# A change to a kernel

A Trainium2 kernel in raw Bass. Each change is traced through the code before it is run; then its result is given, and at the end why.

## The inputs

From the reference program:

~~~python
D_MODEL = 1024
BATCH = 1
SEQ = 512
DEPTH = 1
HEAD_DIM = 64
NSA_HEADS = 8
NSA_KV_GROUPS = 2
NSA_GROUP_SIZE = NSA_HEADS // NSA_KV_GROUPS
CMP_BLOCK = 32
CMP_STRIDE = 16
CMP_HIDDEN = 128
SEL_BLOCK = 64
SEL_TOP_N = 16
WINDOW = 512
Q_BLOCK = 128
FORCE_BONUS = 1.0e4
ROPE_THETA = 500000.0
ROPE_DIM = HEAD_DIM // 4
SGU_GROUPS = 4
SGU_CHUNK = 128
SGU_WIDTH = 512
SGU_GROUP_DIM = SGU_WIDTH // SGU_GROUPS
FFN_HIDDEN = -(-(8 * D_MODEL) // (3 * 256)) * 256
Q_WIDTH = NSA_HEADS * HEAD_DIM
KV_WIDTH = NSA_KV_GROUPS * HEAD_DIM
NSA_GATE_WIDTH = 3 * NSA_HEADS
MERGE_GATE_WIDTH = 2 * D_MODEL
IN_PROJ_WIDTH = Q_WIDTH + 6 * KV_WIDTH + NSA_GATE_WIDTH + 2 * SGU_WIDTH + MERGE_GATE_WIDTH
DEEPNORM_ALPHA = (2.0 * DEPTH) ** 0.25
DEEPNORM_BETA = (8.0 * DEPTH) ** -0.25
LN_EPS = 1e-5
NEG_INF = -1e30
kernel_name = "nsa_gmlp_hybrid_deepnorm"
~~~

The reference program's inputs, by name, type and shape:

~~~text
x: float32 [1, 512, 1024]
positions: int32 [1, 512]
w_in: float32 [1, 1024, 4376]
pe_ck: float32 [1, 32, 64]
w_ck1: float32 [1, 2048, 128]
w_ck2: float32 [1, 128, 64]
pe_cv: float32 [1, 32, 64]
w_cv1: float32 [1, 2048, 128]
w_cv2: float32 [1, 128, 64]
ln_sgu_g: float32 [1, 512]
ln_sgu_b: float32 [1, 512]
w_spatial: float32 [1, 4, 128, 128]
b_spatial: float32 [1, 4, 128]
w_branch_nsa: float32 [1, 512, 1024]
w_branch_sgu: float32 [1, 512, 1024]
w_out: float32 [1, 1024, 1024]
ln1_g: float32 [1, 1024]
ln1_b: float32 [1, 1024]
w_ffn_gate: float32 [1, 1024, 2816]
w_ffn_up: float32 [1, 1024, 2816]
w_ffn_down: float32 [1, 2816, 1024]
ln2_g: float32 [1, 1024]
ln2_b: float32 [1, 1024]
~~~

## The kernel

This version passes the check below. Parts that the changes do not touch are left out, as marked.

~~~python
def build_layer(nc, T):
    import math
    from contextlib import ExitStack
    import numpy as np
    import concourse.bass as bass
    from concourse import mybir
    fp32 = mybir.dt.float32
    f32r = mybir.dt.float32r
    i32 = mybir.dt.int32
    ALU = mybir.AluOpType
    ACT = mybir.ActivationFunctionType
    AX = mybir.AxisListType
    ds = bass.ds
    P = 128
    SEQ, D = T["x"].shape[1:]
    MT = SEQ // P
# ... lines 17 to 24 left out
    F = T["w_ffn_gate"].shape[2]
    FT = F // P
# ... lines 27 to 29 left out
    ALPHA = 2.0 ** 0.25
# ... lines 31 to 39 left out
    U_FILL0 = 14
    N_MERGE = 2 * D // 256
    U_BRANCH = U_FILL0 + N_MERGE - 2
    U_OUT = U_BRANCH + 4
    U_FFN = U_OUT + 4
    U_DOWN = U_FFN + FT
# ... lines 46 to 51 stand in the diff
    FILL_FIRST = 2
    x_d = T["x"][0].rearrange("(m p) c -> p m c", p=P)
    out_d = T["out"][0].rearrange("(m p) c -> p m c", p=P)
    x_t_d = T["x_t"].rearrange("(k p) s -> p k s", p=P)
    w_in_d = T["w_in"][0].rearrange("(k p) n -> p k n", p=P)
    ck1_d = T["w_ck1"][0].rearrange("(j p) h -> p j h", p=P)
# ... lines 58 to 63 left out
    down_d = T["w_ffn_down"][0].rearrange("(f p) n -> p f n", p=P)
# ... lines 65 to 72 left out
    with ExitStack() as ctx:
        def sb(name, shape, dt, scope=ctx):
            return scope.enter_context(nc.sbuf_tensor(name, shape, dt))
        def sem(name):
            return ctx.enter_context(nc.semaphore(name))
        stage0 = sb("stage0", [P, 2048], fp32)
        lent = ExitStack()
        stage1 = sb("stage1", [P, 2048], fp32, lent)
        lent.close()
        vs = sb("vs", [P, 2048], f32r)
        stage = (stage0, stage1)
        wh = sb("wh", [P, 2, 2048], f32r)
# ... lines 85 to 90 stand in the diff
        first = ExitStack()
        prob = sb("prob", [P, 2, G, SEQ], fp32, first)
        pcmp = sb("pcmp", [P, G, MT, PAIRS, NB], fp32, first)
        pth = sb("pth", [P, 1152], f32r, first)
        ptl = sb("ptl", [P, 1152], f32r, first)
        arena = sb("arena", [P, 10240], fp32, first)
        oth = sb("oth", [P, PAIRS, SEQ], f32r, first)
        otl = sb("otl", [P, PAIRS, SEQ], f32r, first)
        sgu_norm = ExitStack()
        ln_g = sb("ln_g", [P, SG], fp32, sgu_norm)
        ln_b = sb("ln_b", [P, SG], fp32, sgu_norm)
        sgu_norm.close()
        vz_pc = sb("vz_pc", [P, 1024], f32r, first)
        sgu_mix = ExitStack()
        wsp = sb("wsp", [P, 4, P], fp32, sgu_mix)
        wth = sb("wth", [P, 4, P], f32r, sgu_mix)
        sgu_mix.close()
        obot = sb("obot", [P, PAIRS, P], fp32, first)
        otop = sb("otop", [P, PAIRS, P], fp32, first)
        wtl = sb("wtl", [P, 4, P], f32r, first)
        bsp = sb("bsp", [P, 4], fp32, first)
        cbias = sb("cbias", [P, MT, NB], fp32, first)
# ... lines 113 to 135 left out
        hid_sg = sb("hid_sg", [P, 2, SEQ], fp32, second)
        y = sb("y", [P, MT, D], fp32, second)
        lng = sb("lng", [P, 2, D], fp32, second)
        lnb = sb("lnb", [P, 2, D], fp32, second)
# ... lines 140 to 143 left out
        mix = sb("mix", [P, 4, 512], fp32, second)
# ... lines 145 to 153 left out
        fact = sb("fact", [P, FT, SEQ], fp32, second)
# ... lines 155 to 199 left out
        late_h, late_l = ath[:, 0:2048], atl[:, 0:2048]
        def raw_quads(b, ks, f):
            return stage[b][:, :].rearrange("p (k n) -> p k n", k=8)[:, ks, P * f:P * f + P]
        K0, K1, K01 = slice(0, 4), slice(4, 8), slice(0, 8)
# ... lines 204 to 206 left out
        def spare_quad(t):
            return t[:, 1, 1536:2048]
        def h_quad(t, ks, half):
            return t[:, ks, 256 * half:256 * half + 256]
        def t_quad(t, q):
            return t[:, 2 * q:2 * q + 2, :].rearrange("p a b -> p (a b)").rearrange("p (k c) -> p k c", c=256)
        def t_raw_quad(q):
# ... lines 214 to 220 stand in the diff
            return t[slot][:, :] if t is stage else t[:, slot, :]
        def w4(t, slot, n=512):
            return ring(t, slot)[:, 0:4 * n].rearrange("p (k n) -> p k n", k=4)
        def w8(t, slot):
            return ring(t, slot).rearrange("p (k n) -> p k n", k=8)
        def w2d(t, slot):
            return ring(t, slot).rearrange("p (f n) -> p f n", f=2)
        def w16(t, slot):
            return ring(t, slot).rearrange("p (j h) -> p j h", j=16)
# ... lines 230 to 236 left out
        def late_count(u, slot):
            return 16 * (u - slot) + LATE[slot]
        w_arrived = [sem("w_arrived0"), sem("w_arrived1")]
        w_hi, w_lo, w_used = sem("w_hi"), sem("w_lo"), sem("w_used")
# ... lines 241 to 282 left out
        ht_done, ht_hi, ht_lo = sem("ht_done"), sem("ht_hi"), sem("ht_lo")
        ffn_half, silu_ok, fact_ok = sem("ffn_half"), sem("silu_ok"), sem("fact_ok")
        t_raw, t_hi, t_lo = sem("t_raw"), sem("t_hi"), sem("t_lo")
        mix_s1, mix_s2, mix_s3, mix_s4 = [sem(f"mix_s{k}") for k in range(1, 5)]
        quad_hi, quad_lo = sem("quad_hi"), sem("quad_lo")
        prod_done, prod_copy, prod_read, sum_ok = sem("prod_done"), sem("prod_copy"), sem("prod_read"), sem("sum_ok")
# ... lines 289 to 294 stand in the diff
            sem("end_out"))
        stored = sem("stored")
        block = ctx.enter_context(nc.Block())
        STEPS = [(qt, g, pr, br) for qt in TILE_ORDER for g in range(G) for pr in range(2) for br in range(3)]
        N_STEPS = len(STEPS)
        SOFT_STEPS = [a for a in range(N_STEPS) if STEPS[a][3] < 2]
        SOFT = {a: s for s, a in enumerate(SOFT_STEPS)}
        PT_BANKS = [0 if br == 2 else (qt + 2) // 2 for qt, g, pr, br in STEPS]
        PAIRED = [qt < 2 and br < 2 for qt, g, pr, br in STEPS]
        S_BEFORE = [sum(br == 0 or br == 1 and not PAIRED[j] for j, (_, _, _, br) in enumerate(STEPS[:a + 1]))
                    for a in range(N_STEPS)]
        def score_cols(i):
            n = P * (STEPS[i][0] + 1)
            at = n if PAIRED[i] and STEPS[i][3] == 1 else 0
            return slice(at, at + n)
# ... lines 310 to 319 left out
        for v in range(N_FILL - 1):
            end = next(i for i in range(N_STEPS + 3) if fills_done(i + 1) >= 2 * v + 2)
# ... lines 322 to 335 left out
        def _(sp):
            def load(u, slot, parts, lo=None):
                sp.wait_ge(w_lo, u - 1 if lo is None else lo)
                for dst, src in parts:
                    sp.dma_start(dst, src).then_inc(w_arrived[slot], 16)
# ... lines 341 to 347 left out
            for k in range(KD):
                sp.dma_start(x_sb[:, k, :], x_t_d[:, k, :]).then_inc(x_arrived[k], 16)
                sp.dma_start(w4(stage, k // 4)[:, k % 4, :], w_in_d[:, k, C_Q:C_Q + 512]).then_inc(q_arrived[k], 16)
# ... lines 351 to 356 left out
            for dst, src in smalls:
                sp.dma_start(dst, src, allow_slow_non_contiguous=True).then_inc(small_arrived, 16)
# ... lines 359 to 371 left out
            load(U_MERGE1, 1, rows8(w_in_d, 1, C_MERGE + 256))
            for v in range(N_FILL):
                u = U_FILL0 + v
                load(u, 0, rows8(w_in_d, 0, C_MERGE + 256 * (2 + v)), u if v else None)
            def nsa_rows(col):
                s = w4(stage, 0)
                return [(s[DH * g:DH * g + DH, :, :], nsa_d[g][:, :, ds(col, 512)]) for g in range(G)]
            load(U_BRANCH, 0, nsa_rows(0), U_BRANCH)
            sp.wait_ge(pv_done, N_STEPS)
            load(U_BRANCH + 1, 1, rows4(sgu_d, 1, 0, 0, 512))
            load(U_BRANCH + 2, 0, nsa_rows(512))
            load(U_BRANCH + 3, 1, rows4(sgu_d, 1, 0, 512, 512))
            sp.wait_ge(o_end, PAIRS)
            sp.dma_start(y[:, :, :], x_d).then_inc(x2_arrived, 16)
            with sp.Fori(0, 2) as c:
                for kh in range(2):
                    load(2 * c + U_OUT + kh, kh, rows4(wout_d, kh, kh, 512 * c, 512))
            sp.wait_ge(mg_lo, KD)
            for i, (g_, b_) in enumerate((("ln1_g", "ln1_b"), ("ln2_g", "ln2_b"))):
                sp.dma_start(lng[:, i, :], as_rows(T[g_][0])).then_inc(ln_arrived, 16)
                sp.dma_start(lnb[:, i, :], as_rows(T[b_][0])).then_inc(ln_arrived, 16)
# ... lines 393 to 406 stand in the diff
                sp.dma_start(out_d[:, m, :], y[:, m, :]).then_inc(stored, 16)
            m = MT - 1
            for half in range(2):
                c = slice(512 * half, 512 + 256 * half)
                sp.wait_ge(h_ok[half], MT + m + 1)
                sp.dma_start(out_d[:, m, c], y[:, m, c]).then_inc(stored, 16)
            sp.wait_ge(stored, 16 * (MT + 2))
        @block.gpsimd
        def _(pool):
# ... lines 416 to 450 left out
            def rotate(src, dst, heads):
# ... lines 452 to 455 left out
                pool.tensor_tensor(t[0], x1, cs, ALU.mult).then_inc(pool_step, 1)
                pool.tensor_tensor(t[1], x2, sn, ALU.mult).then_inc(pool_step, 1)
                pool.tensor_tensor(t[2], x2, cs, ALU.mult).then_inc(pool_step, 1)
                pool.tensor_tensor(t[3], x1, sn, ALU.mult).then_inc(pool_step, 1)
# ... lines 460 to 478 left out
            pool.tensor_tensor(k[..., HALF:2 * HALF], t[2], t[3], ALU.add).then_inc(roped, 1)
            pool.wait_ge(small_arrived, 160)
            for c, tok in ((0, tok_k), (1, tok_v)):
                step(pool.memset(flat[:, c, :, :, NCB:NB], 0.0))
                pool.wait_ge(tok, 4)
# ... lines 484 to 492 left out
                pool.tensor_tensor(flatl[:, c, :], src, flath[:, c, :].bitcast(fp32),
                                   ALU.subtract).then_inc(flat_ok, 1)
            pool.wait_ge(vln_ok, MT)
            pool.memset(vz_pc[:, :].bitcast(fp32), 0.0).then_inc(vz_zero, 1)
            pool.wait_ge(w_lo, U_MERGE1 + 1)
            for br, v in ((0, kva[:, :, 3 * P:4 * P]), (1, kvb[:, :, P:2 * P])):
                for g in range(G):
                    src = v[:, :, DH * g:DH * g + DH]
                    hi = v_t[:, br, :, g, g, :]
                    step(pool.tensor_copy(hi, src))
                    pool.tensor_tensor(v_t[:, br, :, g, 1 - g, :], src, hi.bitcast(fp32),
                                       ALU.subtract).then_inc(vs_ok, 1)
            for i in range(N_STEPS + 3):
                if i - 1 in SOFT:
# ... lines 507 to 512 left out
                    pool.tensor_scalar(prob[:, a % 2, 1, 0:n], prob[:, a % 2, 1, 0:n], rinv[:, a % 2, 1:2],
                                       gates[:, qt, g, 2 * pr + 1, 1 + br:2 + br], ALU.mult,
                                       ALU.mult).then_inc(p_ok[1], 1)
# ... lines 516 to 555 left out
        def _(act):
            def split(u, slot, n=2048):
                came, count = arrived(u)
                act.wait_ge(w_arrived[came], count)
                act.wait_ge(w_used, u - 1)
                act.copy(wh[:, slot, 0:n], stage[came][:, 0:n]).then_inc(w_hi, 1)
            def late_split(u, slot):
                act.wait_ge(w_arrived[slot], 16 * (u - slot) + LATE[slot])
                act.wait_ge(w_used, u - 1)
                act.copy(wh[:, slot, :], stage[slot][:, :]).then_inc(w_hi, 1)
            def hi(dst, src):
                return act.copy(dst, src)
# ... lines 568 to 602 left out
            def operand_hi(t):
                act.wait_ge(tr_done, t + 1)
                bank = ps[:, 4 + t % 4, :]
# ... lines 606 to 743 left out
            with act.Fori(0, 2) as c:
                late_split(2 * c + U_BRANCH + 2, 0)
                for f in range(4):
                    act.wait_ge(mg_ok, 4 * c + f + 1)
                    act.copy(xh[:, ds(4 * c + f, 1), :], merge[:, ds(4 * c + f, 1), :]).then_inc(mg_hi, 1)
                late_split(2 * c + U_BRANCH + 3, 1)
            def split_to(dst, u, slot, used):
                act.wait_ge(w_arrived[slot], arrived(u)[1])
                act.wait_ge(w_used, used)
                act.copy(dst, stage[slot][:, :]).then_inc(w_hi, 1)
# ... lines 754 to 765 left out
            act.wait_ge(w_arrived[1], arrived(U_FFN + 1)[1])
            act.mul(second_l[:, :], stage[1][:, :], -1.0).then_inc(second_neg, 1)
            hi(second_h[:, :], stage[1][:, :]).then_inc(w_hi, 1)
# ... lines 769 to 777 left out
            def t_hi_of(k, q):
                act.wait_ge(t_raw, k + 1)
                hi(t_quad(xh, q), t_raw_quad(q)).then_inc(t_hi, 1)
            def silu_rows(i):
                u = 2 * i + U_FFN
                for f in range(2):
                    if f == 0:
                        act.wait_ge(ffn_half, 2 * i + 1)
                    else:
                        act.wait_ge(w_used, u + 1)
                    act.activation(hid_sg[:, f, :], ps[:, f, :], ACT.Silu).then_inc(silu_ok, 1)
# ... lines 789 to 793 left out
            act.wait_ge(fact_ok, 2)
            silu_rows(1)
            def mix_hi(n, pair):
# ... lines 797 to 799 left out
                hi(quads(wh, 2 + 2 * pair, 2), quads(mix, 2 * pair, 2)).then_inc(quad_hi, 1)
            def raw_hi(n, b):
                act.wait_ge(w_arrived[b], late_count(n + U_SEVEN, b))
                hi(quads(wh, 0, 2), raw_quads(b, K01, 0)).then_inc(quad_hi, 1)
            def last_hi(n, b):
                act.wait_ge(w_used, n + U_SEVEN)
                hi(quads(wh, 6), raw_quads(b, K1, 1)).then_inc(w_hi, 1)
            def prod_out(n):
                act.wait_ge(prod_done, 5 * n + 1)
                act.copy(part_sum[:, 0, :], ps[:, 0, 0:256]).then_inc(prod_copy, 1)
            def silu_sums(n, f):
                act.wait_ge(sum_ok, 2 * n + f + 1)
                act.activation(hid_sg[:, f, :], hid_sg[:, f, :], ACT.Silu).then_inc(silu_ok, 1)
# ... lines 813 to 830 left out
            act.wait_ge(w_used, U_SEVEN - 1)
            raw_hi(0, 0)
            mix_hi(0, 0)
            act.wait_ge(w_used, U_SEVEN)
            mix_hi(0, 1)
            last_hi(0, 0)
            hi(spare_quad(wh), fact[:, 0, :]).then_inc(tile0_hi, 1)
            seven(0, 0, begin=True)
            seven(1, 1)
            with act.Fori(1, N_SEVEN // 2 - 1) as j:
# ... lines 841 to 843 left out
            def tiles_hi(j, slot):
                act.copy(ah[:, slot, :, :], fact[:, ds(2 * j, 2), :]).then_inc(a_hi, 1)
            n = N_SEVEN - 1
            act.wait_ge(w_arrived[0], late_count(U_DOWN, 0))
            act.wait_ge(prod_read, 4 * n - 2)
            prod_out(n)
            act.wait_ge(prod_done, 5 * n + 2)
            hi(wh[:, 0, 0:1024], stage[0][:, 0:1024]).then_inc(quad_hi, 1)
            act.wait_ge(prod_done, 5 * n + 3)
            hi(wh[:, 0, 1024:2048], stage[0][:, 1024:2048]).then_inc(w_hi, 1)
            hi(ah[:, 0, 1, :], fact[:, 1, :]).then_inc(a_hi, 1)
            act.wait_ge(tile0_used, 1)
# ... lines 856 to 871 stand in the diff
            act.mul(mix[:, 1, 0:256], lng[:, 1, c], mv[:, MT - 1, 0:1]).then_inc(end_shift, 1)
            act.wait_ge(end_root, 1)
            act.wait_ge(end_mid, 1)
            act.mul(mix[:, 2, 0:256], mix[:, 0, 0:256], nrm[:, MT - 1, 3:4]).then_inc(end_scaled, 1)
            act.wait_ge(end_out, 1)
            act.dma_start(out_d[:, MT - 1, c], y[:, MT - 1, c]).then_inc(stored, 16)
        @block.vector
        def _(dve):
            step = Steps(dve, dve_step)
            def split(u, slot, n=2048):
                dve.wait_ge(w_hi, u + 1)
                dve.tensor_tensor(wl[:, slot, 0:n], stage[slot][:, 0:n], wh[:, slot, 0:n].bitcast(fp32),
                                  ALU.subtract).then_inc(w_lo, 1)
            def fill_split(u):
                dve.wait_ge(w_hi, u + 1)
                dve.tensor_tensor(wl[:, u % 2, :], stage[0][:, :], wh[:, u % 2, :].bitcast(fp32),
                                  ALU.subtract).then_inc(w_lo, 1)
            def lo(dst, src, h):
                return dve.tensor_tensor(dst, src, h.bitcast(fp32), ALU.subtract)
            def q_lo(k):
                if k % 4 < 3:
                    dve.wait_ge(quarter_hi, 3 * (k // 4) + k % 4 + 1)
                else:
                    dve.wait_ge(w_hi, k // 4 + 1)
                lo(w4(wl, k // 4)[:, k % 4, :], w4(stage, k // 4)[:, k % 4, :], w4(wh, k // 4)[:, k % 4, :]).then_inc(
                    quarter_lo if k % 4 < 3 else w_lo, 1)
            for k in range(KD):
                dve.wait_ge(xt_hi, k + 1)
                lo(xl[:, k, :], x_sb[:, k, :], xh[:, k, :]).then_inc(xt_lo, 1)
                q_lo(k)
            def chunk(u, c, dst, n, n_next=2048, both=True):
                split(u + 2, 0, n_next)
                dve.wait_ge(rows_done, 3 * c + 2)
                dve.tensor_copy(dst[:, 1, :], ps[:, 1, 0:n]).then_inc(raw_dve, 1)
                dve.wait_ge(w_used, u + 2)
                dve.tensor_copy(dst[:, 3, :], ps[:, 3, 0:n]).then_inc(raw_dve, 1)
# ... lines 908 to 918 left out
            def operand_lo(t):
                bank = ps[:, 4 + t % 4, :]
                if t < 4:
                    dve.wait_ge(op_hi, 4 * (t - 1))
                    for shifted in range(2):
                        for g in range(G):
                            of, to = rows_of(g), rows_of(g ^ shifted)
                            lo(k_t(atl, t - 2, g)[to, :], bank[of, :], k_t(ath, t - 2, g)[of, :]).then_inc(op_lo, 1)
                else:
                    for h in range(2):
# ... lines 929 to 931 left out
                        dve.scalar_tensor_tensor(out=q[other, :], in0=bank[r, :], scalar=-SCALE,
                                                 in1=q[r, :].bitcast(fp32), op0=ALU.mult,
                                                 op1=ALU.subtract).then_inc(op_lo, 1)
# ... lines 935 to 941 left out
            lo(w2l[:, :, :], w2[:, :, :], w2h[:, :, :]).then_inc(w2_lo, 1)
# ... lines 943 to 945 left out
            dve.wait_ge(w_used, U_U + 2)
            dve.tensor_copy(u_raw[:, 3, :], ps[:, 3, :]).then_inc(raw_dve, 1)
            dve.wait_ge(part_hi, 1)
            lo(wl[:, 1, 0:1024], stage[1][:, 0:1024], wh[:, 1, 0:1024]).then_inc(part_lo, 1)
            dve.wait_ge(w_hi, U_MERGE0 + 1)
            lo(wl[:, 1, 1024:2048], stage[1][:, 1024:2048], wh[:, 1, 1024:2048]).then_inc(w_lo, 1)
# ... lines 952 to 955 left out
            dve.tensor_scalar(vrs[:, 0, :], vmv[:, :, 1], EPS, None, ALU.add).then_inc(vsq_in, 1)
# ... lines 957 to 963 left out
            def normalise_v(tiles):
                for m in tiles:
                    step(dve.scalar_tensor_tensor(out=v_raw[:, m, :], in0=v_raw[:, m, :], scalar=vmv[:, m, 0:1],
                                                  in1=ln_g[:, :], op0=ALU.subtract, op1=ALU.mult))
                    dve.scalar_tensor_tensor(out=v_raw[:, m, :], in0=v_raw[:, m, :], scalar=vrs[:, 3, m:m + 1],
                                             in1=ln_b[:, :], op0=ALU.mult, op1=ALU.add).then_inc(vln_ok, 1)
            def hidden_lo(c):
                dve.wait_ge(hid_hi, c + 1)
                src = ps[:, 2 + c, 256:256 + G * NB]
                if c == 0:
                    lo(hidl[:, :], src, hidh[:, :]).then_inc(hid_lo, 1)
                else:
                    lo(hvl[:, :, :, :], each_head(src), hvh[:, :, :, :]).then_inc(hid_lo, 1)
            split(U_CV, 0)
            dve.wait_ge(wt_hi, 1)
            lo(wtl[:, :, :], wsp[:, :, :], wth[:, :, :]).then_inc(wt_lo, 1)
# ... lines 980 to 1132 left out
            def split_to(dst, src_h, u, slot):
                dve.wait_ge(w_hi, u + 1)
                lo(dst, stage[slot][:, :], src_h).then_inc(w_lo, 1)
            def moments(m, half):
                return dve.bn_stats(stat[:, m, half, :], y[:, m, 512 * half:512 * half + 512])
            def add_rows(m, half, bank):
                ym = y[:, m, 512 * half:512 * half + 512]
                return dve.scalar_tensor_tensor(out=ym, in0=ym, scalar=ALPHA, in1=ps[:, bank, :], op0=ALU.mult,
                                                op1=ALU.add)
# ... lines 1142 to 1151 left out
            def norm(k):
# ... lines 1153 to 1170 left out
                end = dve.scalar_tensor_tensor(out=t, in0=t, scalar=1.5, in1=r, op0=ALU.add, op1=ALU.mult)
# ... lines 1172 to 1238 left out
            for k, q in enumerate((0, 2, 1, 3)):
                dve.wait_ge(t_hi, k + 1)
                lo(t_quad(xl, q), t_raw_quad(q), t_quad(xh, q)).then_inc(t_lo, 1)
            def mix_second(n, b):
                dve.wait_ge(mix_s1, n + 1)
                dve.tensor_tensor(quads(mix, 1), quads(mix, 0), raw_quads(b, K0, 0), ALU.subtract).then_inc(mix_s2, 1)
            def mix_fourth(n, b):
                dve.wait_ge(mix_s2, n + 1)
                dve.tensor_tensor(quads(mix, 2), raw_quads(b, K1, 0), quads(mix, 1), ALU.subtract).then_inc(mix_s4, 1)
            def raw_lo(n, b):
                dve.wait_ge(quad_hi, 3 * n + 1)
                lo(quads(wl, 0, 2), raw_quads(b, K01, 0), quads(wh, 0, 2)).then_inc(quad_lo, 1)
            def mix_lo(n, pair):
                dve.wait_ge(quad_hi, 3 * n + 2 + pair)
                lo(quads(wl, 2 + 2 * pair, 2), quads(mix, 2 * pair, 2), quads(wh, 2 + 2 * pair, 2)).then_inc(quad_lo, 1)
            def last_lo(n, b):
                dve.wait_ge(w_hi, n + U_SEVEN + 1)
                lo(quads(wl, 6), raw_quads(b, K1, 1), quads(wh, 6)).then_inc(w_lo, 1)
# ... lines 1257 to 1261 left out
            first, shared = part_sum[:, 0:1, :], part_sum[:, 1:2, :]
            def sum_11(n, b):
                if b == 0:
                    dve.wait_ge(fact_ok, n + 4)
                dve.wait_ge(prod_copy, n + 1)
                dve.wait_ge(prod_done, 5 * n + 2)
                dve.tensor_tensor(tile_half(n, b, 0, 0), first, prod(1), ALU.add).then_inc(prod_read, 1)
            def sums_shared(n, b, begin=False):
# ... lines 1270 to 1272 left out
                dve.tensor_tensor(shared, first, prod(5), ALU.add).then_inc(prod_read, 1)
                dve.wait_ge(prod_read, 4 * n + 2)
                dve.tensor_tensor(tile_half(n, b, 1, 1), shared, prod(4), ALU.add).then_inc(prod_read, 1)
            def sum_12(n, b):
                dve.wait_ge(prod_done, 5 * n + 4)
                dve.wait_ge(prod_read, 4 * n + 3)
                dve.tensor_tensor(tile_half(n, b, 0, 1), tile_half(n, b, 1, 1), prod(6), ALU.add).then_inc(sum_ok, 1)
            def sum_22(n, b):
# ... lines 1281 to 1284 left out
                dve.tensor_tensor(tile_half(n, b, 1, 0), shared, prod(7), ALU.add).then_inc(prod_read, 1)
            def sum_21(n, b):
                dve.wait_ge(w_used, n + U_SEVEN + 1)
                dve.wait_ge(prod_read, 4 * n + 4)
                half = tile_half(n, b, 1, 0)
                dve.tensor_tensor(half, half, prod(2), ALU.add).then_inc(sum_ok, 1)
            def fact_of(n, f):
# ... lines 1292 to 1294 left out
                dve.tensor_tensor(gt, hid_sg[:, f:f + 1, :], gt, ALU.mult).then_inc(fact_ok, 1)
# ... lines 1296 to 1319 left out
            lo(spare_quad(wl), fact[:, 0, :], spare_quad(wh)).then_inc(tile0_lo, 1)
# ... lines 1321 to 1326 left out
            def tiles_lo(j, slot):
                dve.wait_ge(a_hi, j + 1)
                dve.tensor_tensor(al[:, slot, :, :], fact[:, ds(2 * j, 2), :], ah[:, slot, :, :].bitcast(fp32),
                                  ALU.subtract).then_inc(a_lo, 1)
            def first_down(part):
                if part:
                    dve.wait_ge(w_hi, U_DOWN + 1)
                else:
                    dve.wait_ge(quad_hi, 3 * N_SEVEN + 1)
                cols = slice(1024 * part, 1024 * part + 1024)
                return lo(wl[:, 0, cols], stage[0][:, cols], wh[:, 0, cols])
# ... lines 1338 to 1342 left out
            sum_22(n, 1)
            sum_21(n, 1)
            first_down(1).then_inc(w_lo, 1)
            dve.wait_ge(a_hi, 1)
            lo(al[:, 0, 1, :], fact[:, 1, :], ah[:, 0, 1, :]).then_inc(a_lo, 1)
            fact_of(n, 0)
# ... lines 1349 to 1370 stand in the diff
                        step.later(end_moments(2 * half))
                        if half == 0:
                            step.later(end_moments(1))
                if m == MT - 1:
                    last = y[:, m, 768:1024]
                    dve.wait_ge(rows_out, 2 * MT + 1)
                    dve.tensor_tensor(last, last, ps[:, 0, 0:256], ALU.add).then_inc(end_sum, 1)
# ... lines 1378 to 1382 left out
        def _(pe):
            def one_pass(i, out, sh, sl, mh, ml, start, stop):
                return pe.matmul(out, (sh, sh, sl)[i], (mh, ml, mh)[i], start=start and i == 0, stop=stop and i == 2)
            def mm3(*product):
                return [one_pass(i, *product) for i in range(3)][-1]
            def mm2(out, stationary, mh, ml, start, stop):
                pe.matmul(out, stationary, mh, start=start, stop=False)
                return pe.matmul(out, stationary, ml, start=False, stop=stop)
# ... lines 1391 to 1396 left out
            def first_part(m, k, i):
                tok = slice(P * m, P * m + P)
# ... lines 1399 to 1408 left out
            for k in range(2, KD):
# ... lines 1410 to 1412 left out
                else:
                    pe.wait_ge(w_lo, k // 4 + 1)
                for m in range(MT):
                    tok = slice(P * m, P * m + P)
# ... lines 1417 to 1420 left out
                if k % 4 == 3:
                    last.then_inc(w_used, 1)
            def tokens(u, lh, ll, n, before, after=None):
                for kh in range(2):
                    pe.wait_ge(w_lo, u + kh + 1)
                    before(kh, None)
                    for m in range(MT):
                        before(kh, m)
                        for k in range(4):
                            kk = 4 * kh + k
                            tok = slice(P * m, P * m + P)
# ... lines 1432 to 1435 left out
                        if m == MT - 1:
                            last.then_inc(w_used, 1)
# ... lines 1438 to 1465 left out
            def merge_piece(u, piece, f):
# ... lines 1467 to 1469 left out
                elif piece == (KD // 2 if u == U_MERGE0 else 0):
                    pe.wait_ge(w_lo, u + 1)
# ... lines 1472 to 1476 left out
                if k == KD - 1:
                    last.then_inc(w_used if half else merge_half, 1)
# ... lines 1479 to 1616 left out
            with pe.Fori(0, 2) as c:
                for b, (oh, ol) in enumerate(((oth, otl), (sgh, sgl))):
# ... lines 1619 to 1631 left out
                    last.then_inc(w_used, 1)
# ... lines 1633 to 1646 left out
            def last_rows(m, kh):
                tok = slice(P * m, P * m + P)
# ... lines 1649 to 1653 left out
                if m == MT - 1:
                    last.then_inc(w_used, 1)
                elif kh == 1:
                    last.then_inc(rows_done, 1)
            pe.wait_ge(w_lo, U_OUT + 3)
            last_rows(0, 0)
            last_rows(1, 0)
            pe.wait_ge(w_lo, U_OUT + 4)
# ... lines 1662 to 1679 left out
            for half in range(2):
                tok = slice(SEQ // 2 * half, SEQ // 2 * half + SEQ // 2)
                for b, (gh, gl) in enumerate(views):
                    if half == 0:
                        pe.wait_ge(w_lo, U_FFN + b + 1)
# ... lines 1685 to 1687 left out
                    for f in range(2):
# ... lines 1689 to 1691 left out
                        if half == 1:
                            last.then_inc(w_used if f else ffn_half, 1)
            pe.wait_ge(silu_ok, 2)
            for b in range(2):
                pe.wait_ge(w_lo, U_FFN + 2 + b + 1)
                for f in range(2):
                    ffn_tile(b, f, w8(wh, b), w8(wl, b)).then_inc(w_used if f else ffn_half, 1)
# ... lines 1699 to 1703 left out
            def seven(n, begin=False):
# ... lines 1705 to 1721 left out
                pe.wait_ge(w_lo, n + U_SEVEN + 1)
                if begin:
                    pe.wait_ge(fact_ok, 4)
                else:
                    pe.wait_ge(sum_ok, 2 * n)
                product(6, 2, t_quad(xh, 3), t_quad(xl, 3)).then_inc(w_used, 1)
# ... lines 1728 to 1730 left out
            with pe.Fori(1, N_SEVEN) as n:
                seven(n)
            def last_columns(quarter, out, j, f, start, stop):
                ring, dh, dl = late[j]
                tok, c = slice(P * (MT - 1), P * MT), slice(256 * quarter, 256 * quarter + 256)
                stationary = [t[:, ring, f, tok] for t in (ah, ah, al)]
                for i, moving in enumerate((dh, dl, dh)):
                    last = pe.matmul(out, stationary[i], moving[:, f, c], start=start and i == 0, stop=stop and i == 2,
                                     skip_group_check=True)
                return last
            def down(m, half, f, ring, dh, dl, start, stop):
                tok = slice(P * m, P * m + P)
# ... lines 1743 to 1748 stand in the diff
                for m in range(MT):
                    for f in range(2):
                        for half in range(2):
                            last = down(m, half, f, slot, w2d(wh, slot), w2d(wl, slot), False, False)
                last.then_inc(w_used, 1)
            pe.wait_ge(quad_lo, 3 * N_SEVEN + 1)
            pe.wait_ge(tile0_lo, 1)
            for m in (2, 0, 3, 1):
                if m == 2:
                    pe.wait_ge(prod_read, 4 * N_SEVEN - 1)
                elif m == 3:
                    pe.wait_ge(prod_read, 4 * N_SEVEN)
                elif m == 1:
                    pe.wait_ge(sum_ok, 2 * N_SEVEN)
                tok = slice(P * m, P * m + P)
                for half in range(2):
                    c = slice(512 * half, 512 * half + 512)
                    last = mm3(ps[:, 2 * m + half, :], spare_quad(wh)[:, tok], spare_quad(wl)[:, tok],
                               w2d(wh, 0)[:, 0, c], w2d(wl, 0)[:, 0, c], True, False)
            last.then_inc(tile0_used, 1)
            pe.wait_ge(w_lo, U_DOWN + 1)
            pe.wait_ge(a_lo, 1)
            for m in range(MT):
                for half in range(2):
# ... lines 1773 to 1784 stand in the diff
                if m == MT - 1:
                    order = order[:4]
# ... lines 1787 to 1794 stand in the diff
                        last.then_inc(rows_out, 1)
            pe.wait_ge(h_ok[1], MT + 1)
            for quarter, out in ((2, ps[:, 7, 0:256]), (3, ps[:, 0, 0:256])):
                for j in (1, 2):
                    for f in range(2):
                        last = last_columns(quarter, out, j, f, quarter == 3 and j == 1 and f == 0, j == 2 and f == 1)
                last.then_inc(rows_out, 1)
_INS = ["x", "positions", "w_in", "pe_ck", "w_ck1", "w_ck2", "pe_cv", "w_cv1", "w_cv2", "ln_sgu_g", "ln_sgu_b",
        "w_spatial", "b_spatial", "w_branch_nsa", "w_branch_sgu", "w_out", "ln1_g", "ln1_b", "w_ffn_gate",
# ... lines 1804 to 1826 left out
~~~

## The check

Each version is built for the chip and then run in the instruction-level simulator with its race detector on. The run must end, and the outputs must be finite and agree with the reference within bounds. A version can fail by a data race, a semaphore race, a deadlock, NaN or inf, wrong values, a read of memory that it has not written, or a refusal by the build. The simulator fills memory that was never written with NaN and refuses most reads of bytes that still belong to an earlier tile.

## Change 1, to the kernel above

~~~diff
--- before.py
+++ after.py
@@ -46,6 +46,14 @@
     U_SEVEN = U_FFN + 4
     N_SEVEN = FT - 4
     N_DOWN = FT // 2
+    DIRECT = (0, 1, 2, 3, 8, 9, 10)
+    BLOCK_TILE = 8
+    U_BLOCK = U_DOWN + 4
+    U_LAST = U_BLOCK + 7
+    BLOCK_RING = (2, 3, 0, 1, 2, 3, 0)
+    LAST_RING = (1, 2, 3)
+    A_BLOCK = (4, 5, 7, 8, 9, 10, 11)
+    A_LAST = 12
     TILE_ORDER = (0, 1, 3, 2)
     FILL_SHARE = {0: 1.0, 1: 1.1, 2: 1.0, 3: 1.1, -1: 0.95}
     FILL_BRANCH = {0: (2.6, 2.3, 1.8), 1: (2.5, 2.2, 2.0), 2: (2.75, 1.75, 2.2), 3: (2.75, 1.75, 2.2)}
@@ -85,6 +93,9 @@
         wl = sb("wl", [P, 2, 2048], f32r)
         xh = sb("xh", [P, KD, SEQ], f32r)
         xl = sb("xl", [P, KD, SEQ], f32r)
+        blocks = ExitStack()
+        quad_raw = sb("quad_raw", [P, 4, 2048], fp32, blocks)
+        blocks.close()
         ath = sb("ath", [P, 4096], f32r)
         atl = sb("atl", [P, 4096], f32r)
         ident = sb("ident", [P, P], fp32)
@@ -214,7 +225,25 @@
             return t_quad(fact, 1 + q // 2) if q % 2 else t_quad(mix, q // 2)
         ah = xh[:, :, :].rearrange("p (r f) s -> p r f s", f=2)
         al = xl[:, :, :].rearrange("p (r f) s -> p r f s", f=2)
+        def fact_quad(k_half, half):
+            f = BLOCK_TILE + 4 * k_half
+            return fact[:, f:f + 4, 256 * half:256 * half + 256]
+        def ring_quad(t, r):
+            return t[:, r, :, :].rearrange("p f (h n) -> p (f h) n", n=256)
+        s1 = hid_sg[:, :, :].rearrange("p f (h n) -> p (f h) n", n=256)
+        s2, s3 = [t[:, 0, :].rearrange("p (k n) -> p k n", k=4) for t in (lng, lnb)]
+        s4 = fact_quad(0, 1)
+        b11, b12, b21, b22 = [quad_raw[:, i, :] for i in range(4)]
+        t1, t4 = [fact[:, f:f + 4, :].rearrange("p f n -> p (f n)") for f in (0, 4)]
+        t2, t3 = mix[:, :, :].rearrange("p a n -> p (a n)"), b12
+        BLOCK_S = (fact_quad(0, 0), fact_quad(1, 0), s2, s1, s3, s4, fact_quad(1, 1))
+        BLOCK_T = (b11, b21, t2, t1, t3, b22, t4)
         ps = ctx.enter_context(nc.psum_tensor("ps", [P, 8, 512], fp32))
+        by_half = ps[:, :, :].rearrange("p (m h) n -> p m h n", h=2)
+        def out_quarter(i, half):
+            return by_half[:, 2 * i:2 * i + 2, half, :]
+        def y_quarter(i, half):
+            return y[:, 2 * i:2 * i + 2, 512 * half:512 * half + 512]
         PT0, O0, M0 = 2, 4, 6
         ST_BANKS = (PT0, PT0 + 1, M0, M0 + 1)
         def ring(t, slot):
@@ -289,6 +318,9 @@
         tile0_hi, tile0_lo, tile0_used = sem("tile0_hi"), sem("tile0_lo"), sem("tile0_used")
         a_hi, a_lo = sem("a_hi"), sem("a_lo")
         second_neg, second_in = sem("second_neg"), sem("second_in")
+        raw_arrived = [sem(f"raw_arrived{i}") for i in range(4)]
+        s_sum, t_sum = sem("s_sum"), sem("t_sum")
+        quarter_out, drained = sem("quarter_out"), sem("drained")
         rows_out = sem("rows_out")
         end_sum, end_by_g, end_shift, end_mid, end_root, end_scaled, end_out = (
             sem("end_sum"), sem("end_by_g"), sem("end_shift"), sem("end_mid"), sem("end_root"), sem("end_scaled"),
@@ -393,14 +425,25 @@
             with sp.Fori(0, FT // 2) as i:
                 load(2 * i + U_FFN, 0, rows8(gate_d, 0, 256 * i))
                 load(2 * i + U_FFN + 1, 1, rows8(up_d, 1, 256 * i))
-            def down(j, slot):
-                s = w2d(stage, slot)
-                load(U_DOWN + j, slot, [(s[:, f:f + 1, :], down_d[:, ds(2 * j + f, 1), :]) for f in range(2)])
-            with sp.Fori(0, N_DOWN // 2) as i:
-                for b in range(2):
-                    down(2 * i + b, b)
-            if N_DOWN % 2:
-                down(N_DOWN - 1, (N_DOWN - 1) % 2)
+            def down(d, lo=None):
+                s, tile = w2d(stage, d % 2), 2 * DIRECT[d]
+                load(U_DOWN + d, d % 2, [(s[:, f:f + 1, :], down_d[:, tile + f:tile + f + 1, :]) for f in range(2)], lo)
+            def raw_quad(k_half, half):
+                f, q = BLOCK_TILE + 4 * k_half, 2 * k_half + half
+                sp.dma_start(quad_raw[:, q, :].rearrange("p (k n) -> p k n", k=4),
+                             down_d[:, f:f + 4, 512 * half:512 * half + 512]).then_inc(raw_arrived[q], 16)
+            down(0)
+            down(1)
+            sp.wait_ge(w_used, U_DOWN)
+            down(2)
+            raw_quad(0, 0)
+            raw_quad(0, 1)
+            raw_quad(1, 1)
+            down(3)
+            raw_quad(1, 0)
+            down(4)
+            down(5)
+            down(6, U_LAST + 1)
             for m in range(MT - 1):
                 for h in h_ok:
                     sp.wait_ge(h, MT + m + 1)
@@ -856,16 +899,50 @@
             late_split(U_DOWN + 1, 1)
             act.wait_ge(fact_ok, FT)
             tiles_hi(1, 1)
-            with act.Fori(0, (N_DOWN - 5) // 2) as i:
-                for b in range(2):
-                    late_split(2 * i + U_DOWN + b + 2, b)
-                    tiles_hi(2 * i + b + 2, b)
-            late_split(U_DOWN + N_DOWN - 3, 0)
-            tiles_hi(N_DOWN - 3, 0)
-            split_to(late_h, U_DOWN + N_DOWN - 2, 1, U_DOWN)
-            tiles_hi(N_DOWN - 2, 2)
-            tiles_hi(N_DOWN - 1, 3)
-            split_to(wh[:, 1, :], U_DOWN + N_DOWN - 1, 0, U_DOWN + N_DOWN - 3)
+            late_split(U_DOWN + 2, 0)
+            tiles_hi(2, 0)
+            def block_s_hi(i):
+                hi(ring_quad(ah, BLOCK_RING[i]), BLOCK_S[i]).then_inc(a_hi, 1)
+            def block_t_hi(i):
+                act.wait_ge(w_used, U_BLOCK + i - 1)
+                act.copy(wh[:, i % 2, :], BLOCK_T[i]).then_inc(w_hi, 1)
+            def last_hi_of(dst, d, used):
+                act.wait_ge(w_arrived[d % 2], late_count(U_DOWN + d, d % 2))
+                act.wait_ge(w_used, used)
+                act.copy(dst, stage[d % 2][:, :]).then_inc(w_hi, 1)
+            def last_tiles_hi(j):
+                act.copy(ah[:, LAST_RING[j], :, :], fact[:, 16 + 2 * j:18 + 2 * j, :]).then_inc(a_hi, 1)
+            block_s_hi(0)
+            block_s_hi(1)
+            late_split(U_DOWN + 3, 1)
+            tiles_hi(3, 1)
+            act.wait_ge(raw_arrived[0], 16)
+            block_t_hi(0)
+            act.wait_ge(s_sum, 2)
+            block_s_hi(2)
+            act.wait_ge(raw_arrived[2], 16)
+            block_t_hi(1)
+            block_s_hi(3)
+            act.wait_ge(t_sum, 2)
+            block_t_hi(2)
+            act.wait_ge(s_sum, 4)
+            block_s_hi(4)
+            block_t_hi(3)
+            block_s_hi(5)
+            act.wait_ge(t_sum, 3)
+            block_t_hi(4)
+            block_s_hi(6)
+            act.wait_ge(raw_arrived[3], 16)
+            block_t_hi(5)
+            last_tiles_hi(0)
+            act.wait_ge(t_sum, 4)
+            block_t_hi(6)
+            act.wait_ge(w_lo, U_BLOCK + 1)
+            last_hi_of(late_h, 4, U_BLOCK + 1)
+            last_tiles_hi(1)
+            last_hi_of(wh[:, 1, :], 5, U_BLOCK + 6)
+            last_tiles_hi(2)
+            last_hi_of(wh[:, 0, :], 6, U_BLOCK + 7)
             for m in range(MT):
                 root(MT + m)
             c = slice(768, 1024)
@@ -1349,22 +1426,98 @@
             fact_of(n, 1)
             split(U_DOWN + 1, 1)
             tiles_lo(1, 1)
-            with dve.Fori(0, (N_DOWN - 5) // 2) as i:
-                for b in range(2):
-                    split(2 * i + U_DOWN + b + 2, b)
-                    tiles_lo(2 * i + b + 2, b)
-            split(U_DOWN + N_DOWN - 3, 0)
-            tiles_lo(N_DOWN - 3, 0)
-            split_to(late_l, late_h, U_DOWN + N_DOWN - 2, 1)
-            tiles_lo(N_DOWN - 2, 2)
-            tiles_lo(N_DOWN - 1, 3)
-            split_to(wl[:, 1, :], wh[:, 1, :], U_DOWN + N_DOWN - 1, 0)
+            split(U_DOWN + 2, 0)
+            tiles_lo(2, 0)
+            def s_add(n, out, x, z, op):
+                if n > 1:
+                    dve.wait_ge(s_sum, n - 1)
+                dve.tensor_tensor(out, x, z, op).then_inc(s_sum, 1)
+            def t_add(n, out, x, z):
+                if n > 1:
+                    dve.wait_ge(t_sum, n - 1)
+                dve.tensor_tensor(out, x, z, ALU.subtract).then_inc(t_sum, 1)
+            def block_s_lo(i):
+                r = BLOCK_RING[i]
+                dve.wait_ge(a_hi, A_BLOCK[i])
+                lo(ring_quad(al, r), BLOCK_S[i], ring_quad(ah, r)).then_inc(a_lo, 1)
+            def block_t_lo(i):
+                dve.wait_ge(w_hi, U_BLOCK + i + 1)
+                lo(wl[:, i % 2, :], BLOCK_T[i], wh[:, i % 2, :]).then_inc(w_lo, 1)
+            def drain(n, i, half, first):
+                if n > 1:
+                    dve.wait_ge(drained, n - 1)
+                yq = y_quarter(i, half)
+                bank = {1: (1, 0), 2: (0, 1), 3: (1, 0), 4: (1, 0), 5: (0, 1), 6: (1, 0)}[n]
+                if first:
+                    out = dve.scalar_tensor_tensor(out=yq, in0=yq, scalar=ALPHA, in1=out_quarter(*bank), op0=ALU.mult,
+                                                   op1=ALU.add)
+                else:
+                    out = dve.tensor_tensor(yq, yq, out_quarter(*bank), ALU.add)
+                out.then_inc(drained, 1)
+            def last_tiles_lo(j):
+                r = LAST_RING[j]
+                dve.wait_ge(a_hi, A_LAST + j)
+                lo(al[:, r, :, :], fact[:, 16 + 2 * j:18 + 2 * j, :], ah[:, r, :, :]).then_inc(a_lo, 1)
+            def last_lo_of(dst, src_h, j):
+                dve.wait_ge(w_hi, U_LAST + j + 1)
+                lo(dst, stage[j % 2][:, :], src_h).then_inc(w_lo, 1)
+            dve.wait_ge(fact_ok, FT)
+            s_add(1, s1, fact_quad(0, 1), fact_quad(1, 1), ALU.add)
+            s_add(2, s2, s1, fact_quad(0, 0), ALU.subtract)
+            s_add(3, s3, fact_quad(0, 0), fact_quad(0, 1), ALU.subtract)
+            s_add(4, s4, fact_quad(1, 0), s2, ALU.subtract)
+            block_s_lo(0)
+            block_s_lo(1)
+            dve.wait_ge(raw_arrived[0], 16)
+            dve.wait_ge(raw_arrived[1], 16)
+            t_add(1, t1, b12, b11)
+            dve.wait_ge(raw_arrived[3], 16)
+            t_add(2, t2, b22, t1)
+            split(U_DOWN + 3, 1)
+            tiles_lo(3, 1)
+            t_add(3, t3, b22, b12)
+            dve.wait_ge(raw_arrived[2], 16)
+            t_add(4, t4, b21, t2)
+            block_t_lo(0)
+            block_s_lo(2)
+            dve.wait_ge(quarter_out, 1)
+            drain(1, 1, 0, True)
+            dve.wait_ge(quarter_out, 2)
+            drain(2, 0, 1, True)
+            block_t_lo(1)
+            block_s_lo(3)
+            dve.wait_ge(w_used, U_BLOCK + 1)
+            drain(3, 0, 0, True)
+            block_t_lo(2)
+            block_s_lo(4)
+            block_t_lo(3)
+            block_s_lo(5)
+            dve.wait_ge(w_used, U_BLOCK + 3)
+            drain(4, 0, 1, False)
+            block_t_lo(4)
+            block_s_lo(6)
+            dve.wait_ge(w_used, U_BLOCK + 4)
+            drain(5, 1, 1, True)
+            block_t_lo(5)
+            last_tiles_lo(0)
+            dve.wait_ge(w_used, U_BLOCK + 5)
+            drain(6, 1, 1, False)
+            block_t_lo(6)
+            last_lo_of(late_l, late_h, 0)
+            last_tiles_lo(1)
+            last_lo_of(wl[:, 1, :], wh[:, 1, :], 1)
+            last_tiles_lo(2)
+            last_lo_of(wl[:, 0, :], wh[:, 0, :], 2)
+            dve.wait_ge(drained, 6)
+            def add_down(m, half):
+                ym = y[:, m, 512 * half:512 * half + 512]
+                return dve.tensor_tensor(ym, ym, ps[:, 2 * m + half, :], ALU.add)
             def end_moments(quarter):
                 return dve.bn_stats(stat_end[:, quarter, :], y[:, MT - 1, 256 * quarter:256 * quarter + 256])
             for m in range(MT):
                 for half in range(2):
                     dve.wait_ge(rows_out, 2 * m + half + 1)
-                    step(add_rows(m, half, 2 * m + half))
+                    step(add_down(m, half))
                     if m < MT - 1:
                         step(moments(m, half))
                     else:
@@ -1743,6 +1896,22 @@
                 c = slice(512 * half, 512 * half + 512)
                 return mm3(ps[:, 2 * m + half, :], ah[:, ring, f, tok], al[:, ring, f, tok], dh[:, f, c], dl[:, f, c],
                            start, stop)
+            def block_product(i, quarter, free, first, last):
+                pe.wait_ge(w_lo, U_BLOCK + i + 1)
+                pe.wait_ge(a_lo, A_BLOCK[i])
+                if free:
+                    pe.wait_ge(drained, free)
+                r = BLOCK_RING[i]
+                for m in range(2):
+                    tok = slice(P * m, P * m + P)
+                    out = ps[:, 2 * (2 * quarter[0] + m) + quarter[1], :]
+                    for k in range(4):
+                        sh, sl = ring_quad(ah, r)[:, k, tok], ring_quad(al, r)[:, k, tok]
+                        mh, ml = w4(wh, i % 2)[:, k, :], w4(wl, i % 2)[:, k, :]
+                        for p, (st, mv_) in enumerate(((sh, mh), (sh, ml), (sl, mh))):
+                            end = pe.matmul(out, st, mv_, start=first and k == 0 and p == 0, stop=last and k == 3 and p == 2,
+                                            skip_group_check=True)
+                end.then_inc(w_used, 1)
             def down_unit(j, slot):
                 pe.wait_ge(w_lo, U_DOWN + 1 + j)
                 pe.wait_ge(a_lo, j + 1)
@@ -1773,12 +1942,27 @@
                     last = down(m, half, 1, 0, w2d(wh, 0), w2d(wl, 0), False, False)
             last.then_inc(w_used, 1)
             down_unit(1, 1)
-            with pe.Fori(1, (N_DOWN - 3) // 2) as i:
-                for b in range(2):
-                    down_unit(2 * i + b, b)
-            late = ((0, w2d(wh, 0), w2d(wl, 0)),
-                    (2, late_h.rearrange("p (f n) -> p f n", f=2), late_l.rearrange("p (f n) -> p f n", f=2)),
-                    (3, w2d(wh, 1), w2d(wl, 1)))
+            down_unit(2, 0)
+            pe.wait_ge(w_lo, U_DOWN + 4)
+            pe.wait_ge(a_lo, 6)
+            for i, half in ((1, 0), (0, 1), (0, 0), (1, 1)):
+                ends = (i, half) in ((1, 0), (0, 1))
+                for m in (2 * i, 2 * i + 1):
+                    for f in range(2):
+                        last = down(m, half, f, 1, w2d(wh, 1), w2d(wl, 1), False, ends and f == 1)
+                if ends:
+                    last.then_inc(quarter_out, 1)
+            last.then_inc(w_used, 1)
+            block_product(0, (1, 0), 1, True, True)
+            block_product(1, (0, 0), 0, False, False)
+            block_product(2, (1, 0), 3, False, True)
+            block_product(3, (0, 1), 2, True, True)
+            block_product(4, (1, 0), 4, False, True)
+            block_product(5, (0, 1), 5, False, False)
+            block_product(6, (1, 0), 6, False, False)
+            late = ((LAST_RING[0], late_h.rearrange("p (f n) -> p f n", f=2), late_l.rearrange("p (f n) -> p f n", f=2)),
+                    (LAST_RING[1], w2d(wh, 1), w2d(wl, 1)),
+                    (LAST_RING[2], w2d(wh, 0), w2d(wl, 0)))
             for m in range(MT):
                 order = ([(half, j) for half in range(2) for j in range(3)] if m else
                          [(half, j) for j in range(3) for half in range(2)])
@@ -1787,8 +1971,8 @@
                 for half, j in order:
                     ring, dh, dl = late[j]
                     if m == 0 and half == 0:
-                        pe.wait_ge(w_lo, U_DOWN + N_DOWN - 2 + j)
-                        pe.wait_ge(a_lo, N_DOWN - 2 + j)
+                        pe.wait_ge(w_lo, U_LAST + j + 1)
+                        pe.wait_ge(a_lo, A_LAST + j)
                     for f in range(2):
                         last = down(m, half, f, ring, dh, dl, False, (j == 2 or m == MT - 1 and half == 1) and f == 1)
                     if j == 2:
~~~

### Trace

1. Hunks in the diff's order.
   - Constants: DIRECT pairs, BLOCK_RING, LAST_RING, A_BLOCK, A_LAST, U_BLOCK = U_DOWN+4, U_LAST = U_DOWN+11.
   - `quad_raw` [P,4,2048] fp32 is placed over `ath`/`atl`.
   - Views: s1 in hid_sg, s2 in lng, s3 in lnb, s4 in fact, t1/t4 in fact tiles 0 to 7, t2 in mix, t3 in b12; PSUM quarter views.
   - Semaphores: raw_arrived[4], s_sum, t_sum, quarter_out, drained.
   - SP: seven `down` loads and four `raw_quad` loads.
   - ACT: the Fori is replaced by straight-line high parts, touching wh, ah rings, late_h, w_hi and a_hi.
   - DVE: sums, low parts, drains into y, and `add_down`.
   - PE: `block_product`, a split unit 3, and new `late` entries and waits.

2. Constants. FFN_HIDDEN is ceil(8192/768)·256 = 2816, so FT = 22 and N_DOWN = 11. DIRECT covers tiles 0 to 7 and 16 to 21; the block covers tiles 8 to 15. All 22 tiles are covered once. U_LAST+3 = U_DOWN+14, which is 4 direct + 7 block + 3 last units.

3. Space and aliasing. quad_raw is 4·2048·4 = 32768 bytes, and ath plus atl are 16384 + 16384. The overlay ends exactly at the end of atl, so nothing beyond it is touched. b11 lies on late_h and b21 on late_l. late_h is written after `act.wait_ge(w_lo, U_BLOCK + 1)`, i.e. after block_t_lo(0) has read b11; t_add(1) precedes that on the DVE queue. late_l is written by DVE after its own reads of b21, and after w_hi shows that ACT's reads are past. Closed.

4. Staging loads. `down(2)` waits w_lo ≥ U_DOWN+1, so unit 0 is split. `down(4)` waits U_DOWN+3 (unit 2), `down(5)` waits U_DOWN+4 (unit 3). The default for `down(6)` would not cover unit 4, and `down(6, U_LAST + 1)` does: that is last_lo_of(…,0). raw_quad follows `sp.wait_ge(w_used, U_DOWN)`. Earlier users of ath/atl are partly in left-out lines, so nothing rests on them.

5. The a_hi count in ACT's order: tile 1 makes 1, tiles_hi(1,1) 2, tiles_hi(2,0) 3, block_s_hi(0) 4, block_s_hi(1) 5, tiles_hi(3,1) 6, block_s_hi(2..6) 7 to 11, last_tiles_hi 12, 13, 14. A_BLOCK = (4,5,7,8,9,10,11) and A_LAST = 12 agree.

6. The a_lo count in DVE's order: 1, 2, 3 for units 0 to 2, block_s_lo(0) 4, block_s_lo(1) 5, tiles_lo(3,1) 6, then 7 to 11 and 12 to 14. PE's `pe.wait_ge(a_lo, 6)` before unit 3 agrees.

7. Does every DVE low part wait for its own high part? block_s_lo uses A_BLOCK[i] and last_tiles_lo uses A_LAST + j, so both are exact. tiles_lo(j, slot) is unchanged: `dve.wait_ge(a_hi, j + 1)`. For j = 1 that is 2 and for j = 2 it is 3, both right. For j = 3 it is 4, yet tiles_hi(3,1) raises a_hi to 6. The value 4 belongs to block_s_hi(0).

8. Does something else order tiles_lo(3,1) after tiles_hi(3,1)? ACT issues `block_s_hi(0)`, `block_s_hi(1)`, `late_split(U_DOWN + 3, 1)`, `tiles_hi(3, 1)`. DVE issues block_s_lo(0) and (1) (a_hi 4, 5), t_add(1), t_add(2), then `split(U_DOWN + 3, 1)`, `tiles_lo(3, 1)`.
   - split waits w_hi ≥ U_DOWN+4, which late_split raises before tiles_hi(3,1) begins.
   - The waits on raw_arrived[0], [1] and [3] are met by DMAs that do not depend on tiles_hi(3,1).
   - The t_sum and s_sum waits are DVE's own.
   So, once w_hi is raised, ACT's write of ah[:,1,:,:] (xh tiles 2 and 3) and DVE's read of the same bytes have no edge between them. DVE spends the split of 2048 columns first, which usually gives ACT's 1024-column copy time to end, but that is timing and not order. The Trainium skill's big-picture page says that engines run in parallel and synchronize only through semaphores. In the old loop a_hi rose by one per unit, so j + 1 named the right copy; the two inserted block_s_hi calls shift it by two. This is a data race on SBUF.

9. A second consequence: `t_add(4, t4, ...)` writes fact tiles 4 to 7. It also relies on ACT's read of fact tiles 6 and 7 in tiles_hi(3,1) being over. Nothing DVE waits on before t_add(4) shows a_hi ≥ 6; t_sum is DVE's own and raw_arrived[2] is a DMA. So a write-after-read pair lacks an edge too. The first later wait that covers it is block_s_lo(2) with a_hi ≥ 7.

10. Ring reuse. block_s_hi(2) writes ring 0 after block_t_hi(0)'s wait w_used ≥ U_BLOCK−1 = U_DOWN+3, unit 2 finished. block_s_hi(3) on ring 1 follows w_used ≥ U_BLOCK, unit 3 finished. Blocks 4, 5, 6 and last 0, 1 follow U_BLOCK+1 to U_BLOCK+5, each matching the ring's last product. last_tiles_hi(2) on ring 3 follows U_BLOCK+6. Closed.

11. S and T sums. s4 overwrites fact_quad(0,1) after s1 and s3 have read it. t3 overwrites b12 after t1 has read it, with t_sum ≥ 2. ACT reads s2 after s_sum ≥ 2, s3 after 4, t2 after t_sum ≥ 2, t3 after 3, t4 after 4. Block 0 reads b11 after raw_arrived[0]; block 1 reads b21 after raw_arrived[2]; block 5 reads b22 after raw_arrived[3]. Closed.

12. PSUM. Quarter (1,0) is banks 4 and 6, (0,1) is 1 and 3. drain 1 follows quarter_out 1, and product 0 with start=True waits drained 1. drain 3 waits w_used U_BLOCK+1 while product 1 works on banks 0 and 2; product 2 waits drained 3. Product 3 restarts (0,1) after drained 2. Product 4 waits drained 4, product 5 waits 5, product 6 waits 6. No drain shares a bank with a running product.

13. Progress. DVE reaches drain 1 after tiles_lo(3,1) and split(3), which need only w_used ≥ U_DOWN+2 through ACT. PE's products need low parts that DVE issues before the drains that wait on them. No cycle appears.

14. Weighing. The arithmetic and ring reuse hold, and no drain shares a bank with a running product. The break found is `dve.wait_ge(a_hi, j + 1)` for j = 3, where 4 is used and 6 is needed; it leaves ah slot 1 and then fact tiles 6 and 7 unordered between ACT and DVE. The missing edge exists on every schedule, so a race detector should report it before any value goes wrong. The forecast is a data race.

Verdict before the run: it fails with a data race (chance of passing: 4 in 100).

### Result

The version failed with a data race.

~~~text
RaceCondition: Single-core race (core 0)
READ(xh) without proper synchronization with prior op WRITE(xh) which is Activation instruction #445, but this READ is only synchronized with Activation instructions through #444.
Prior Instruction I-1460 : ACT TensorCopy out=[dt.float32r@xh_set+1024:[[4096, 128], [1, 1024]]] in=[dt.float32@fact_set+3072:[[11264, 128], [1, 1024]]]  update:S[a_hi]++1
Current Instruction I-2907 : DVE TensorTensor wait:S[a_hi]>=4 out=[dt.float32r@xl_set+1024:[[4096, 128], [1, 1024]]] in=[dt.float32@fact_set+3072:[[11264, 128], [1, 1024]], dt.float32@xh_set+1024:[[4096, 128], [1, 1024]]] op=AluOpType.subtract  update:S[a_lo]++1
~~~

## Why change 1 failed

Another version passed the same check. Against the failing version (the hunks that bear on the fault; 6 others are left out):

~~~diff
--- before.py
+++ after.py
@@ -1474,7 +1475,8 @@
             dve.wait_ge(raw_arrived[3], 16)
             t_add(2, t2, b22, t1)
             split(U_DOWN + 3, 1)
-            tiles_lo(3, 1)
+            dve.wait_ge(a_hi, 6)
+            lo(al[:, 1, :, :], fact[:, 6:8, :], ah[:, 1, :, :]).then_inc(a_lo, 1)
             t_add(3, t3, b22, b12)
             dve.wait_ge(raw_arrived[2], 16)
             t_add(4, t4, b21, t2)
~~~

DVE's `tiles_lo(3, 1)` waits `a_hi >= j + 1` = 4. ACT's order gives tile 1 → 1, `tiles_hi(1, 1)` → 2, `tiles_hi(2, 0)` → 3, `block_s_hi(0)` → 4, `block_s_hi(1)` → 5, and only then `tiles_hi(3, 1)` → 6. The wait is met by `block_s_hi(0)`. The preceding `split(U_DOWN + 3, 1)` waits for `late_split`'s w_hi, which likely is why the read counts as ordered through Activation #444. The copy right after it, #445 (I-1460), writes `xh_set+1024`, ring slot 1, from `fact_set+3072`, tiles 6 and 7. I-2907 reads those bytes with `wait:S[a_hi]>=4`.

Before the change, a_hi rose once per unit, so `j + 1` named the right copy. The two inserted `block_s_hi` calls broke that for j = 3 only.

The repair writes `dve.wait_ge(a_hi, 6)` in front of the same subtraction. This adds the missing edge and cures the fault.

The deciding rule, from the Trainium skill's big-picture page and the message, is that engines run in parallel and only semaphores order them. A chip is exposed too: DVE could subtract stale high parts. The split of 2048 columns makes that unlikely in time, but does not order it (not run).

The trace in hindsight. The forecast was right. Steps 7 and 8 decided it, and the message prints exactly their pair.

Step 9 has one false remark: "The first later wait that covers it is block_s_lo(2)". `block_t_lo(0)` comes earlier on DVE and waits w_hi ≥ U_BLOCK + 1, raised by ACT's `block_t_hi(0)`, which follows `tiles_hi(3, 1)`. Its second pair, `t_add(4)` overwriting fact tiles 6 and 7, still lacked an edge. The passing version orders it by the a_hi ≥ 6 wait.

Step 13 is incomplete: drain 1 also follows `block_t_lo(0)`, which needs w_used ≥ U_DOWN + 3; no cycle results.

Step 4 left earlier users of ath and atl to left-out lines. The failing run does not settle steps 10 to 13.

To carry over. When increments of a shared counting semaphore are inserted between existing ones, recount every wait whose threshold comes from an index formula, helpers reused unchanged included, and check that it names its own producer.
